# A change to a kernel

A Trainium2 kernel in Tile. Each change is traced through the code before it is run; then its result is given, and at the end why.

## The inputs

From the reference program:

~~~python
D_MODEL = 1024
BATCH = 1
SEQ = 512
DEPTH = 2
MLA_HEADS = 8
MLA_NOPE = 64
MLA_ROPE = 32
MLA_V = 64
MLA_Q_RANK = 256
MLA_KV_RANK = 128
ROPE_BASE = 10000.0
Q_BLOCK = 128
POS_MAX_OFFSET = 4096
MLSTM_HEADS = 4
MLSTM_DH = 64
MLSTM_CHUNK = 64
M_INIT = -1e30
SSD_HEADS = 4
SSD_HEADDIM = 64
SSD_GROUPS = 2
SSD_HPG = SSD_HEADS // SSD_GROUPS
SSD_STATE = 128
SSD_CONV = 5
SSD_CHUNK = 128
MLA_OUT = MLA_HEADS * MLA_V
MLSTM_W = MLSTM_HEADS * MLSTM_DH
SSD_INNER = SSD_HEADS * SSD_HEADDIM
MIX_WIDTH = MLA_OUT + MLSTM_W + SSD_INNER
SSD_CONV_DIM = SSD_INNER + 2 * SSD_GROUPS * SSD_STATE
IN_SIZES = (MLA_Q_RANK, MLA_KV_RANK, MLA_ROPE,
            MLSTM_W, MLSTM_W, MLSTM_W, MLSTM_W, 4 * MLSTM_HEADS,
            SSD_INNER, SSD_CONV_DIM, 2 * SSD_HEADS)
IN_WIDTH = sum(IN_SIZES)
N_GROUPS = 4
EXPERTS_PER_GROUP = 4
N_EXPERTS = N_GROUPS * EXPERTS_PER_GROUP
TOP_K = 2
D_EXPERT = 256
DEEPNORM_ALPHA = (2 * DEPTH) ** 0.25
DEEPNORM_BETA = (8 * DEPTH) ** -0.25
def setup_inputs(seed=0):
    out = dict(first_inputs(seed))
    for name, value in second_inputs(seed + 1).items():
        if name != "x":
            out[name + "_2"] = value
    return out
def setup_inputs(seed=0):
    import zlib
    import numpy as np
    out = dict(_drawn_inputs(seed))
    spreads = {}
    factors = {'mla_q_norm': 8.0,
     'mla_kv_norm': 8.0,
     'mlstm_norm': 6.533,
     'ssd_conv_b': 3.964,
     'ssd_d': 8.0,
     'ssd_norm': 4.462,
     'router_group_b': 5.733,
     'router_expert_b': 7.81}
    for name, (base, spread) in spreads.items():
        noise = np.random.default_rng([zlib.crc32(name.encode()), seed]).standard_normal(out[name].shape)
        drawn = base * np.exp(spread * noise) if base else spread * noise
        out[name] = __import__('jax').numpy.asarray(drawn.astype(out[name].dtype))
    for name, factor in factors.items():
        out[name] = (out[name] * factor).astype(out[name].dtype)
    return out
~~~

## The kernel

This version passes the check below. Parts that the changes do not touch are left out, as marked.

~~~python
import math
from contextlib import ExitStack
import numpy as np
import concourse.bass as bass
import concourse.tile as tile
from concourse import mybir
from concourse._compat import with_exitstack
from concourse.masks import make_identity
F32 = mybir.dt.float32
F16 = mybir.dt.float16
BF16 = mybir.dt.bfloat16
I32 = mybir.dt.int32
AF = mybir.ActivationFunctionType
ALU = mybir.AluOpType
AX = mybir.AxisListType
PSUM = bass.MemoryType.PSUM
DRAM = bass.MemoryType.DRAM
P = 128
T = 512
NT = 4
# ... lines 21 to 26 left out
NEXP = 16
# ... lines 28 to 35 left out
class Kern:
    EW = 6
    def __init__(self, ctx, tc, ap, out, tap=None):
        self.ctx, self.tc, self.nc, self.ap, self.out = ctx, tc, tc.nc, ap, out
        self.tap = tap or (lambda *a: None)
        p = lambda name, bufs, **k: ctx.enter_context(self.pool(name, bufs, **k))
        self.cst = p("cst", 1)
        self.wst = p("wst", 2)
        self.wsp = p("wsp", 4)
        self.xtp = p("xtp", 1)
        self.sm = p("sm", 2)
        self.ps = p("ps", 1, space=PSUM)
# ... lines 48 to 50 left out
    def pool(self, name, bufs=1, **k):
        return self.tc.tile_pool(name=name, bufs=bufs, reuse_waits="tile", **k)
    def acc(self, name="acc", tag=None):
        self.turn = not getattr(self, "turn", False)
# ... lines 55 to 60 stand in the diff
        nc, c = self.nc, self.cst
        self.idf = c.tile([P, P], F32, name="idf")
        make_identity(nc, self.idf)
# ... lines 64 to 81 left out
        nc.vector.tensor_copy(self.sel, sel.unsqueeze(2).to_broadcast([8, 8, P]))
    def wload(self, src, n, scale, pool=None, stage=None):
        nc = self.nc
        wsp = pool or self.wsp
        wst = self.wst
# ... lines 87 to 89 left out
        st = wst.tile([P, 2048], F32, tag="wst", name="wst", bufs=2)
        nc.sync.dma_start(st[:, :n], src)
        wh = wsp.tile([P, 2048], F16, tag="wh", name="wh")
        wl = wsp.tile([P, 2048], F16, tag="wl", name="wl")
        for a in range(0, n, 1024):
            b = min(n, a + 1024)
            nc.scalar.activation(wh[:, a:b], st[:, a:b], AF.Copy, scale=scale)
            nc.vector.scalar_tensor_tensor(wl[:, a:b], st[:, a:b], scale, wh[:, a:b],
                                           op0=ALU.mult, op1=ALU.subtract)
        return wh, wl
    def split(self, hi, lo, src, scale=1.0):
        nc = self.nc
        nc.scalar.activation(hi, src, AF.Copy, scale=scale)
        nc.vector.scalar_tensor_tensor(lo, src, scale, hi, op0=ALU.mult, op1=ALU.subtract)
# ... lines 104 to 108 left out
    def rsqrt(self, name, a, n):
        nc = self.nc
        y = self.sm.tile([P, 32], F32, tag="rs_y", name=name)[:, :n]
        q = self.sm.tile([P, 32], F32, tag="rs_q", name=name + "q")[:, :n]
        nc.vector.tensor_scalar(y.bitcast(I32), a.bitcast(I32), -0.5, float(0x5F3759DF),
                                op0=ALU.mult, op1=ALU.add)
        if n == 1:
            h = self.sm.tile([P, 1], F32, tag="rs_h", name=name + "h")
            nc.vector.tensor_scalar(h, a, -0.5, None, op0=ALU.mult)
        for _ in range(3):
            if n == 1:
                nc.vector.scalar_tensor_tensor(q, y, h, y, op0=ALU.mult, op1=ALU.mult)
            else:
                nc.vector.scalar_tensor_tensor(q, y, -0.5, y, op0=ALU.mult, op1=ALU.mult)
                nc.vector.tensor_tensor(q, q, a, op=ALU.mult)
            nc.vector.scalar_tensor_tensor(y, q, 1.5, y, op0=ALU.add, op1=ALU.mult)
        return y
    def xT_tiles(self, pool, tag):
        return [pool.tile([P, KD, T], F16, tag=tag + i, name=tag + i) for i in "hl"]
    def xT_tile(self, src, t, dst, scale):
        nc = self.nc
        ts = slice(t * P, (t + 1) * P)
        for g in range(2):
            ps = self.pso("xT")
# ... lines 133 to 137 left out
    def layernorm(self, x, src, u, g, b):
        nc = self.nc
        st = self.sm.tile([P, 2, 6], F32, name="ln_st")
        mv = self.sm.tile([P, 2], F32, name="ln_mv")
        for h in range(2):
            nc.vector.bn_stats(st[:, h, :], src[h])
        nc.vector.bn_aggr(mv, st.rearrange("p a b -> p (a b)"))
        a = self.sm.tile([P, 1], F32, name="ln_a")
        nc.vector.tensor_scalar(a, mv[:, 1:2], u * u, 1e-5, op0=ALU.mult, op1=ALU.add)
        for h in range(2):
            hs = slice(h * 512, (h + 1) * 512)
            nc.vector.scalar_tensor_tensor(x[:, hs], src[h], mv[:, 0:1], g[:, hs], op0=ALU.subtract, op1=ALU.mult)
        rs = self.rsqrt("ln_rs", a, 1)
        nc.vector.scalar_tensor_tensor(x, x, rs, b, op0=ALU.mult, op1=ALU.add)
# ... lines 152 to 160 left out
    def rms_x(self, pool, x, g):
# ... lines 162 to 164 left out
        nc.scalar.activation(xn, x, AF.Square, accum_out=a)
        nc.vector.tensor_scalar(a, a, 1.0 / D, 1e-6, op0=ALU.mult, op1=ALU.add)
        rs = self.rsqrt("xn_rs", a, 1)
        nc.vector.scalar_tensor_tensor(xn, x, rs, g, op0=ALU.mult, op1=ALU.mult)
# ... lines 169 to 182 left out
    def finish(self, nx, pool, t, x, g=None, scale=1.0):
# ... lines 184 to 192 left out
        if kind == "moe":
            xr = pool.tile([P, 2, D], F16, tag="xrow", name="xrow", bufs=2)
            nc.scalar.activation(xr[:, 0, :], x, AF.Copy)
            nc.gpsimd.tensor_tensor(xr[:, 1, :], x, xr[:, 0, :], op=ALU.subtract)
            nc.scalar.dma_start(nx["rows"][t * P:(t + 1) * P, :], xr.rearrange("p a d -> p (a d)"))
            xa = pool.tile([P, D], F32, tag="xa", name="xa", bufs=2)
# ... lines 199 to 206 left out
    def mix_part(self, pool, k, src):
        ps = self.pso("mixT")
        for t in range(NT):
            self.nc.tensor.transpose(ps[:, t * P:(t + 1) * P], src[:, t, :], self.idf)
        self.split(self.mT[0][:, k, :], self.mT[1][:, k, :], ps, AS)
    def proj_out(self, l, key, cur, nx, ln=None):
        nc, tc = self.nc, self.tc
        with self.pool("po", 1) as po:
# ... lines 215 to 220 left out
            for t in range(NT):
                x = po.tile([P, D], F32, tag="px", name="px", bufs=2)
                if ln is not None:
                    ps = [self.tm_gemm(m[0], m[1], ch[h], 512, t, "gO", res=(cur["xT"], h))
                          for h in range(2)]
                    self.layernorm(x, ps, u, lg, lb)
                else:
                    nc.scalar.dma_start(x, cur["res"][t * P:(t + 1) * P])
                    for h in range(2):
                        ps = self.tm_gemm(m[0], m[1], ch[h], 512, t, "gO")
# ... lines 231 to 236 left out
    def rope1_tables(self):
        nc, c = self.nc, self.c1
# ... lines 239 to 244 left out
        with self.pool("rp", 1) as rp:
# ... lines 246 to 254 left out
            nc.vector.tensor_scalar(nn, nn, magic, None, op0=ALU.subtract)
            c1 = 6.28125
            c2 = float(np.float32(int((2 * math.pi - c1) * 2 ** 21) / 2 ** 21))
            c3 = 2 * math.pi - c1 - c2
            for cc in (c1, c2, c3):
# ... lines 260 to 268 left out
            ps = self.pso("tabk")
# ... lines 270 to 272 left out
    def params1(self, l):
        nc, c = self.nc, self.p1
        pr = {}
        for name, n in (("gq", 2), ("gkv", 1), ("cw", 6 * 6)):
            pr[name] = c.tile([P, n], F32, name=name)
            nc.gpsimd.dma_start(pr[name], self.ap["p1_" + name][l])
        for name, n in (("gb", 24), ("alog", 8), ("mng", 256), ("sng", 256), ("sd", 4)):
            pr[name] = c.tile([P, n], F32, name=name)
            self.bcast_row(pr[name], self.ap["p1_" + name][l], n)
        return pr
    def tm_gemm(self, xh, xl, chunks, n, t, name, tag=None, res=None):
        ps = self.acc(name, tag)
        parts = [(wh, wl, k) for wh, wl, ks in chunks for k in range(ks)]
        for i, (wh, wl, k) in enumerate(parts):
            self.mm3(ps[:, :n], xh[:, i, t * P:(t + 1) * P], xl[:, i, t * P:(t + 1) * P],
                     wh[:, k * n:(k + 1) * n], wl[:, k * n:(k + 1) * n], i == 0, i == len(parts) - 1)
            if i == 0 and res is not None:
                (rh, rl), h = res
                for j in range(4):
                    c = slice(j * P, (j + 1) * P)
# ... lines 293 to 300 stand in the diff
                kk = k0 + k
                self.mm3(ps[:m, :], wh[:, k * n + c0:k * n + c0 + m], wl[:, k * n + c0:k * n + c0 + m],
                         xh[:, kk, :], xl[:, kk, :], kk == 0, kk == last)
            k0 += ks
        return ps
    def block1(self, l, cur):
        with ExitStack() as es:
            with self.pool("p1") as self.p1:
                with self.pool("p2", 2, side="right") as self.p2, self.pool("dr", 1, space=DRAM) as self.dr:
# ... lines 310 to 314 left out
    def mixer1(self, l, cur):
        p1 = self.p1
        pr = self.params1(l)
        xh, xl = cur["xT"]
# ... lines 319 to 324 left out
        cA = load("wA", None, 472)
        with r("la") as la:
            with r("qa") as self.qa:
                with r("gp") as self.gp:
                    pa = self.qa.tile([P, NT, 472], F32, name="pa")
# ... lines 330 to 336 stand in the diff
                        self.nc.scalar.activation(junk[:, :128], pa[:, t, 256:384], AF.Square,
                                                  accum_out=ss[:, 1, t:t + 1])
                    cD = load("wB", 2, 512)
                    cC = load("wB", 1, 512)
                    self.gates1(l, pr, pa)
                lat = self.mla_latents(la, pr, pa, ss)
            with r("qm") as qm, r("m1") as m1:
                with r("s1") as self.q1, r("s2") as s2:
                    sd = self.ssd_tiles()
# ... lines 346 to 358 stand in the diff
    def gates1(self, l, pr, pa):
        nc, p1 = self.nc, self.p1
        gr = self.gp.tile([P, NT, 24], F32, name="gr")
        nc.vector.tensor_tensor(gr, pa[:, :, 448:472], pr["gb"].unsqueeze(1).to_broadcast([P, NT, 24]),
# ... lines 363 to 367 left out
        z = self.gp.tile([P, NT, 16], F32, name="gz")
# ... lines 369 to 381 left out
        nc.scalar.activation(pr["alog"], pr["alog"], AF.Exp)
# ... lines 383 to 387 left out
        for j, g in ((1, 2), (3, 3)):
            nc.vector.scalar_tensor_tensor(
                mt[:, :, 32 * j:32 * j + 4], sp[:, :, 4 * g:4 * g + 4], -1.0,
                pr["alog"][:, 4 * (g - 2):4 * (g - 2) + 4].unsqueeze(1).to_broadcast([P, NT, 4]),
# ... lines 392 to 399 left out
        for nm, src in (("rowL", mt), ("rowI", mi)):
            ps = self.pso(nm)
# ... lines 402 to 406 left out
        L, I = rows
        cs_ = self.gp.tile([P, T], F32, name="cs")
        if not hasattr(self, "segf"):
            self.segf = self.c1.tile([P, T], F32, name="segf")
# ... lines 411 to 418 left out
        nc.vector.tensor_tensor(ub, I, cs_, op=ALU.subtract)
# ... lines 420 to 428 left out
        fr, br = slice(0, 32), slice(64, 96)
        cme = self.sm.tile([P, NT], F32, name="cme")
        dc = self.sm.tile([P, NT], F32, name="dc")
# ... lines 432 to 435 left out
        nc.vector.tensor_tensor(dc[fr, 1:4], cme[fr, 0:3], cme[fr, 1:4], op=ALU.subtract)
        nc.vector.tensor_tensor(dc[br, 0:3], cme[br, 1:4], cme[br, 0:3], op=ALU.subtract)
        for q, e_ in ((32, 127), (96, 0)):
            r = slice(q, q + 32)
            tot = c3[r, :, e_:e_ + 1]
            nc.vector.tensor_copy(dc[r], tot[:, :, 0])
            nc.vector.tensor_tensor(u3[r], tot.to_broadcast([32, NT, P]), c3[r], op=ALU.subtract)
# ... lines 443 to 452 left out
        nc.vector.tensor_tensor(w3[fr, 1:4], n3[fr, 1:4], cme[fr, 0:3].unsqueeze(2).to_broadcast([32, 3, P]),
                                op=ALU.add)
        nc.vector.tensor_tensor(w3[br, 0:3], n3[br, 0:3], cme[br, 1:4].unsqueeze(2).to_broadcast([32, 3, P]),
# ... lines 456 to 460 left out
        nc.vector.tensor_tensor(we.rearrange("p (c i) -> p c i", c=NT), u3,
                                cme.unsqueeze(2).to_broadcast([P, NT, P]), op=ALU.subtract)
# ... lines 463 to 465 left out
        nc.vector.tensor_tensor(
            dd, self.idf.rearrange("p (q r) -> p q r", q=4)[:, :, :4].unsqueeze(3).to_broadcast([P, 4, 4, NT]),
            dc.unsqueeze(1).unsqueeze(1).to_broadcast([P, 4, 4, NT]), op=ALU.mult)
        ones = self.gp.tile([P, P], F32, name="ones")
        nc.gpsimd.memset(ones, 1.0)
        ps = self.pso("decb")
# ... lines 472 to 474 left out
        self.ubc = p1.tile([P, NT, P], F32, name="ubc")
        self.wec = p1.tile([P, NT, 4, 4], F32, name="wec")
# ... lines 477 to 483 stand in the diff
                nc.scalar.activation(self.ubc, ps.rearrange("p (t f) -> p t f", t=NT), AF.Copy)
            elif i == 1:
# ... lines 486 to 488 left out
    def mla_latents(self, la, pr, pa, ss):
        nc, p1 = self.nc, self.qa
# ... lines 491 to 493 left out
        rs = self.rsqrt("mla_rs", a.rearrange("p a b -> p (a b)"), 8)
# ... lines 495 to 502 left out
        for t in range(NT):
            nc.scalar.activation(pa[:, t, 0:256], pa[:, t, 0:256], AF.Copy, scale=rs[:, t:t + 1])
            nc.scalar.activation(pa[:, t, 256:384], pa[:, t, 256:384], AF.Copy, scale=rs[:, 4 + t:5 + t])
        cq = [la.tile([P, 2, T], F16, name="cq%d" % i) for i in range(2)]
        ckv = [la.tile([P, 1, T], F16, name="ckv%d" % i) for i in range(2)]
        krh = [la.tile([P, T], F16, name="krh%d" % i) for i in range(2)]
        gs = p1.tile([P, 3], F32, name="gs")
# ... lines 510 to 516 stand in the diff
            if j < 2:
                self.split(cq[0][:, j], cq[1][:, j], ps, gs[:, j:j + 1])
            elif j == 2:
# ... lines 520 to 523 left out
    def mla(self, p1, l, lat):
        nc, p2 = self.nc, self.p2
# ... lines 526 to 529 left out
        for t in range(NT):
            ps = self.acc("gV")
# ... lines 532 to 537 left out
        def project(g):
            mx = p2.tile([P, NT, HG], F32, name="mx")
            for i, h in enumerate(range(g * HG, (g + 1) * HG)):
# ... lines 541 to 547 stand in the diff
                    nc.gpsimd.tensor_copy(K[h][j][64:128], krh[j][64:128])
                if h % 2 == 0:
                    kps = self.fm_gemm(ckv[0], ckv[1], wkv, 1024, h * 64, P, "gK")
                self.split(K[h][0][0:64], K[h][1][0:64], kps[64 * (h % 2):64 * (h % 2) + 64],
                           1.0 / WS_UKV)
                for t in range(NT):
                    ps = self.acc("sM")
                    nc.tensor.matmul(ps, Q[h][0][:, t * P:(t + 1) * P], K[h][0], start=True, stop=True)
                    nc.vector.tensor_reduce(mx[:, t, i:i + 1], ps, axis=AX.X, op=ALU.max)
            return self.max_rows(mx, HG)
        mrow = project(0)
        for g in range(8 // HG):
            nrow = project(g + 1) if (g + 1) * HG < 8 else None
            for i, h in enumerate(range(g * HG, (g + 1) * HG)):
                pt = self.softmax_T(
                    lambda s, ps, st: [
                        self.mm3(ps, K[h][0][:, s * P:(s + 1) * P], K[h][1][:, s * P:(s + 1) * P],
                                 Q[h][0], Q[h][1], True, False),
                        nc.tensor.matmul(ps, self.sel[:HG, i, :], mrow[:HG], start=False, stop=True)],
                    scale, [0] * NT, v[0] is None)
                o = self.pso("o")
# ... lines 569 to 575 stand in the diff
            mrow = nrow
    def max_rows(self, mx, n):
        nc = self.nc
        nc.vector.tensor_scalar(mx, mx, -1.0 / 256, None, op0=ALU.mult)
        ps = self.pso("mxT")
        for t in range(NT):
            nc.tensor.transpose(ps[:n, t * P:(t + 1) * P], mx[:, t, :], self.idf)
        mrow = self.p2.tile([8, T], F16, tag="mrow", name="mrow")
        nc.scalar.activation(mrow[:n], ps[:n], AF.Copy)
        return mrow
    def ptile(self, name="pt"):
        return self.ptp.tile([P, T], F32, tag=name, name=name, bufs=self.npt[name != "pt"])
    def softmax_T(self, scores, scale, starts, halves):
        nc, out = self.nc, []
        for s in range(NT):
# ... lines 591 to 593 left out
            e = self.ptile("pe" if halves else "pt")
            nc.scalar.activation(e[:, c:], ps[:, c:], AF.Exp, scale=scale / (AS * AS))
            if halves:
                hl = self.ptile().bitcast(F16).rearrange("p (a t) -> p a t", a=2)
                nc.scalar.activation(hl[:, 0, c:], e[:, c:], AF.Copy)
                nc.vector.tensor_tensor(hl[:, 1, c:], e[:, c:], hl[:, 0, c:], op=ALU.subtract)
# ... lines 600 to 622 left out
    def pv(self, out, terms):
        mm = self.nc.tensor.matmul
        for i, (p, b, v) in enumerate(terms):
            bs, first, last = slice(b * P, (b + 1) * P), i == 0, i == len(terms) - 1
# ... lines 627 to 632 left out
    def norm_out(self, o, stride, dv, dst):
        nc = self.nc
        o3 = o[:, :NT * stride].rearrange("p (t d) -> p t d", t=NT)
        r = self.sm.tile([P, NT, 1], F32, tag="rcp", name="rcp")
        nc.vector.reciprocal(r, o3[:, :, dv:dv + 1])
        nc.vector.tensor_tensor(dst, o3[:, :, :dv], r.to_broadcast([P, NT, dv]), op=ALU.mult)
    def ssd_tiles(self):
        p1 = self.q1
        return {"bc": p1.tile([P, 4, T], F32, name="bc"), "bt": p1.tile([P, 2, NT, P], F32, name="bt"),
                "xs": p1.tile([P, NT, 256], F32, name="xs"),
                "sz": p1.tile([P, NT, 256], F32, name="sz")}
    def ssd_conv(self, b, pr, xh, xl, cC, cD, sd, u):
# ... lines 645 to 653 stand in the diff
        nc.scalar.activation(xp[:, 2:T + 2], ps, AF.Copy, scale=u)
        y = p1.tile([P, T], F32, tag="cvy", name="cvy", bufs=1)
        nc.scalar.activation(y, xp[:, 0:T], AF.Identity, scale=cw[:, b, 0:1], bias=cw[:, b, 5:6])
# ... lines 657 to 668 stand in the diff
            if b < 2:
                nc.scalar.activation(sd["xs"][:, :, b * P:(b + 1) * P], p3, AF.Copy, scale=0.5)
            else:
                nc.scalar.activation(sd["bt"][:, b - 2], p3, AF.Copy)
# ... lines 673 to 679 stand in the diff
                    self.mm3(ps[:, :256], xh[:, kk, t * P:(t + 1) * P], xl[:, kk, t * P:(t + 1) * P],
                             wh[:, k * 512:k * 512 + 256], wl[:, k * 512:k * 512 + 256], kk == 0, kk == 7)
            th = p2.tile([P, 256], F32, tag="zth", name="zth")
            nc.scalar.activation(th, ps[:, :256], AF.Tanh, scale=0.5 * u)
            nc.vector.scalar_tensor_tensor(sz[:, t, :], th, 1.0, ps[:, :256], op0=ALU.add, op1=ALU.mult)
    def decays(self, pool, rows, h, q):
        nc = self.nc
        e = pool.tile([P, 2, NT, P], F32, tag="dk", name="dk", bufs=2)
        nc.sync.dma_start(e.rearrange("p d c i -> p (d c i)"),
                          rows[h:h + 1].rearrange("h d t -> h (d t)").partition_broadcast(P))
        for d_, m in enumerate((self.m_lt, self.m_gt)):
            nc.gpsimd.tensor_tensor(e[:, d_], e[:, d_], m.unsqueeze(1).to_broadcast([P, NT, P]), op=ALU.add)
# ... lines 692 to 695 left out
    def blocks(self, lhs, rhs):
        ps = self.pss("diag")
        for t in range(NT):
            ts = slice(t * P, (t + 1) * P)
# ... lines 700 to 703 left out
    def ssd_core(self, s2, m1, g, pr, sd, u):
        nc, p1, p2, dt = self.nc, self.q1, self.p2, self.dt
        bc, bt, xs, sz = (sd[k] for k in ("bc", "bt", "xs", "sz"))
        gc = slice(g * P, (g + 1) * P)
        B, C = bc[:, g], bc[:, 2 + g]
        xg = xs[:, :, gc].rearrange("p t (e d) -> p t e d", e=2)
        wd = s2.tile([P, NT, 2, 2], F32, name="wd")
        xw = s2.tile([P, NT, 2, P], F32, tag="xw", name="xw")
        for d_ in range(2):
            nc.vector.tensor_tensor(wd[:, :, d_], self.wec[:, :, 2 * d_ + 1, 2 * g:2 * g + 2],
                                    dt[:, :, 4 * d_ + 2 * g:4 * d_ + 2 * g + 2], op=ALU.mult)
            t3 = slice(d_, d_ + 3)
            nc.vector.tensor_tensor(xw[:, t3, d_].rearrange("p t (e d) -> p t e d", e=2), xg[:, t3],
# ... lines 717 to 723 stand in the diff
                nc.tensor.matmul(ps[:, c:c + n], bt[:, g, t], xw[:, t, a:b].rearrange("p d n -> p (d n)"),
                                 start=True, stop=True)
# ... lines 726 to 732 stand in the diff
            nc.scalar.activation(st[:, ts[0], d_], U[ts[0] - step, d_], AF.Copy)
            for t in ts[1:]:
                for e in range(2):
                    ec = slice(64 * e, 64 * e + 64)
                    nc.vector.scalar_tensor_tensor(
# ... lines 738 to 743 stand in the diff
            h = 2 * g + e
            dk = self.decays(m1, self.d_nc[1], h, 1)
            w = dk[:, 0]
            nc.vector.tensor_tensor(w, w, dt[:, :, h:h + 1].to_broadcast([P, NT, P]), op=ALU.mult)
# ... lines 748 to 750 left out
            pe = s2.tile([P, T], F32, tag="spe", name="spe", bufs=2)
# ... lines 752 to 756 left out
        for e in range(2):
            h = 2 * g + e
            xv = xs[:, :, h * 64:(h + 1) * 64]
# ... lines 760 to 769 stand in the diff
                nc.tensor.matmul(ps[:, c:c + n], C[:, t * P:(t + 1) * P],
                                 st[:, t, a:b].rearrange("p d n -> p (d n)"), start=True, stop=True)
                r = self.flo[:, t, 2 * a + 1:2 * b:2, 2 * g:2 * g + 2]
                nc.vector.tensor_tensor(ti[:, t, a:b].rearrange("p d (e n) -> p d e n", e=2),
                                        ps[:, c:c + n].rearrange("p (d e n) -> p d e n", d=b - a, e=2),
                                        r.unsqueeze(3).to_broadcast([P, b - a, 2, 64]), op=ALU.mult)
# ... lines 776 to 779 left out
        a = self.sm.tile([P, NT], F32, tag="ssda", name="ssda")
        for t in range(NT):
            sq = p2.tile([P, P], F32, tag="dg", name="ssq")
            nc.scalar.activation(sq, yg[:, t], AF.Square, accum_out=a[:, t:t + 1])
        nc.vector.tensor_scalar(a, a, 1.0 / 128, 1e-6, op0=ALU.mult, op1=ALU.add)
        rs = self.rsqrt("ssd_rs", a, NT)
# ... lines 786 to 817 stand in the diff
            self.qs = p1.tile([P, 2, T], F32, tag="mqs", name="mqs", bufs=2)
            for j in range(2):
                nc.sync.dma_start(self.qs[64 * j:64 * j + 64].rearrange("p d t -> p (d t)"),
                                  self.d_wi[h + j:h + j + 1].rearrange("h d t -> h (d t)").partition_broadcast(64))
            for d_ in range(2):
                ts = slice(P * (1 - d_), P * (4 - d_))
                nc.vector.tensor_tensor(self.qs[:, d_, ts], self.qs[:, d_, ts], q[i][:, ts], op=ALU.mult)
            self.mst = p1.tile([P, NT, 2, 66], F32, tag="mst", name="mst", bufs=2)
        vw = p1.tile([P, NT, 2, 66], F32, tag="vw", name="vw", bufs=1)
        for d_ in range(2):
# ... lines 828 to 834 stand in the diff
            nc.tensor.matmul(ps[:, c:c + n], kt[:, i, t], vw[:, t, a:b].rearrange("p d n -> p (d n)"),
                             start=True, stop=True)
            for d_ in range(a, b):
                U[t, d_] = ps[r, c:c + 66]
                c += 66
        for d_ in range(2):
            ts = (1, 2, 3) if d_ == 0 else (2, 1, 0)
            step = 1 if d_ == 0 else -1
            nc.scalar.activation(self.mst[r, ts[0], d_], U[ts[0] - step, d_], AF.Copy)
            for t in ts[1:]:
                nc.vector.scalar_tensor_tensor(self.mst[r, t, d_], self.mst[r, t - step, d_],
                                               self.dec[r, 2 * d_, h, t - step:t - step + 1], U[t - step, d_],
                                               op0=ALU.mult, op1=ALU.add)
        dk = self.decays(p1, self.d_nc[0], h, 0)
        ps = self.blocks(k[i][r], q[i][r])
        for d_ in range(2):
            e = dk[:, d_].rearrange("p c i -> p (c i)")
            nc.vector.tensor_tensor(e, ps, e, op=ALU.mult)
            o = self.pso("lo")
            for t in range(NT):
                inter = self.DST[t][0] <= d_ < self.DST[t][1]
                c = slice(t * 66, t * 66 + 65)
# ... lines 857 to 861 left out
            den = self.sm.tile([P, NT, 1], F32, tag="den", name="den")
            nc.vector.tensor_scalar(den, o3[:, :, 64:65], -1.0, None, op0=ALU.mult)
            nc.vector.tensor_tensor(den, den, o3[:, :, 64:65], op=ALU.max)
# ... lines 865 to 895 stand in the diff
        nc.vector.tensor_scalar(self.tri, self.m_gt, 0.0, None, op0=ALU.is_lt)
        self.ones_h = c.tile([P, P], F16, name="ones_h")
# ... lines 898 to 907 left out
    def first_max(self, mp, v, name):
# ... lines 909 to 912 left out
        rev = self.rev4.unsqueeze(1).to_broadcast([P, NT, 4])
        nc.vector.tensor_reduce(m, v, axis=AX.X, op=ALU.max)
        nc.vector.tensor_tensor(oh, v, m.to_broadcast([P, NT, 4]), op=ALU.is_equal)
        nc.vector.tensor_tensor(oh, oh, rev, op=ALU.mult)
        nc.vector.tensor_reduce(k, oh, axis=AX.X, op=ALU.max)
        nc.vector.tensor_tensor(oh, oh, k.to_broadcast([P, NT, 4]), op=ALU.is_equal)
        return oh, m
    def moe(self, l, cur):
        nc, tc = self.nc, self.tc
        with ExitStack() as es:
            mp = es.enter_context(self.pool("mp", 1))
            m2 = es.enter_context(self.pool("m2", 2))
            xh, xl = cur["xT"]
# ... lines 926 to 933 left out
            ps = self.pso("rlog")
            for t in range(NT):
                for k in range(KD):
                    self.mm3(ps[:, 20 * t:20 * t + 20], xh[:, k, t * P:(t + 1) * P], xl[:, k, t * P:(t + 1) * P],
                             wrh[:, k], wrl[:, k], k == 0, k == KD - 1)
            lg = mp.tile([P, NT, 20], F32, name="lg")
            nc.vector.scalar_tensor_tensor(lg, ps[:, :80].rearrange("p (t e) -> p t e", t=NT),
                                           1.0 / (AS * WS_IN), rb.unsqueeze(1).to_broadcast([P, NT, 20]),
# ... lines 942 to 944 left out
            nc.vector.tensor_tensor(ge, lg[:, :, 0:4], gm.to_broadcast([P, NT, 4]), op=ALU.subtract)
            nc.scalar.activation(ge, ge, AF.Exp)
            gp = mp.tile([P, NT, 1], F32, name="gp")
            nc.vector.tensor_reduce(gp, ge, axis=AX.X, op=ALU.add)
            nc.vector.reciprocal(gp, gp)
            sel = mp.tile([P, NT, 4], F32, name="esel")
            tmp = mp.tile([P, NT, 4], F32, name="etmp")
            for g in range(4):
                dst = sel if g == 0 else tmp
                nc.vector.tensor_tensor(dst, lg[:, :, 4 + 4 * g:8 + 4 * g],
                                        oh[:, :, g:g + 1].to_broadcast([P, NT, 4]), op=ALU.mult)
                if g:
                    nc.vector.tensor_tensor(sel, sel, tmp, op=ALU.add)
            o1, e1 = self.first_max(mp, sel, "e1")
            s2 = mp.tile([P, NT, 4], F32, name="s2")
            nc.vector.scalar_tensor_tensor(s2, o1, NEG, sel, op0=ALU.mult, op1=ALU.add)
            o2, e2 = self.first_max(mp, s2, "e2")
            w2 = mp.tile([P, NT, 1], F32, name="w2")
            w1 = mp.tile([P, NT, 1], F32, name="w1")
            nc.vector.tensor_tensor(w2, e2, e1, op=ALU.subtract)
# ... lines 965 to 969 left out
            nc.vector.tensor_tensor(s2, o1, o2, op=ALU.add)
            nc.vector.tensor_tensor(o1, o1, w1.to_broadcast([P, NT, 4]), op=ALU.mult)
            nc.vector.tensor_tensor(o2, o2, w2.to_broadcast([P, NT, 4]), op=ALU.mult)
# ... lines 973 to 976 left out
            for g in range(4):
                og = oh[:, :, g:g + 1].to_broadcast([P, NT, 4])
                nc.vector.tensor_tensor(msk[:, :, 4 * g:4 * g + 4], s2, og, op=ALU.mult)
                nc.vector.tensor_tensor(cmb[:, :, 4 * g:4 * g + 4], o1, og, op=ALU.mult)
            nc.vector.tensor_copy(mskh, msk)
            ps = self.pso("pos")
# ... lines 983 to 1017 left out
            chunks = [(e, i) for e in range(NEXP) for i in range(3)]
# ... lines 1019 to 1050 left out
            def front(e):
# ... lines 1052 to 1056 left out
                for i in range(2):
                    pt = self.pso("xgT", F16, 1024)
# ... lines 1059 to 1092 left out
        ps = self.acc("gu", "acc")
# ... lines 1094 to 1099 left out
    def expert_out(self, m2, ps, dn, c, put):
        nc = self.nc
        us = 1.0 / (AS * WS_IN)
        th = m2.tile([P, 256], F32, tag="eth", name="eth")
# ... lines 1104 to 1106 left out
        pt = self.pss("hT")
# ... lines 1108 to 1151 left out
    def mix2(self, l, cur):
        nc, b1 = self.nc, self.b1
        xh, xl = cur["xT"]
# ... lines 1155 to 1197 left out
        def dput(h, ot):
            i, m = divmod(h, 2)
            for half, o in enumerate(ot):
# ... lines 1201 to 1203 left out
                if m == 0 and half == 0:
                    self.mo = b1.tile([P, NT, P], F32, tag="mo", name="mo")
# ... lines 1206 to 1213 left out
            if m == 1:
                d = self.mo
                a = self.sm.tile([P, NT], F32, tag="dss", name="dss")
                sq = self.p2.tile([P, P], F32, tag="dsq", name="dsq", bufs=1)
# ... lines 1218 to 1220 left out
                rs = self.rsqrt("d_rs", a, NT)
# ... lines 1222 to 1234 left out
    def put_head(self, k, h, o):
        if h % 2 == 0:
            self.mo = self.b1.tile([P, NT, P], F32, tag="mo", name="mo")
# ... lines 1238 to 1240 left out
    def diff_lambda(self, l):
# ... lines 1242 to 1245 left out
        pr = b1.tile([P, 2, 64], F32, name="lpp")
# ... lines 1247 to 1250 left out
        nc.vector.tensor_reduce(s, pr, axis=AX.X, op=ALU.add)
# ... lines 1252 to 1269 left out
    def heads_T(self, src, tag, name, bufs):
        nc = self.nc
        o = self.p2.tile([P, 2, T], F16, tag=tag, name=name, bufs=bufs)
        pt = self.pso(name + "p", F16, 1024)
# ... lines 1274 to 1278 left out
    def qk_heads(self, xh, xl, ch, tab, norm, all_q, u):
        nc, p2 = self.nc, self.p2
        ra = p2.tile([P, 2, NT, 4, 64], F32, tag="ra", name="ra", bufs=2)
        st = p2.tile([P, 2, NT, 4, 128], F16, tag="qst", name="qst", bufs=1)
        ss = self.sm.tile([P, 2, NT, 4], F32, tag="qkss", name="qkss")
        for t in range(NT):
            ps = self.tm_gemm(xh, xl, ch, 512, t, "gqk", "acc")
            self.rope(ra[:, :, t], ps, tab, t, 2, 4)
            if norm:
                sq = p2.tile([P, 512], F32, tag="rsq", name="rsq")
                nc.scalar.activation(sq, ps, AF.Square, scale=u)
                nc.vector.tensor_reduce(ss[:, :, t], sq.rearrange("p (a h d) -> p a h d", a=2, h=4),
                                        axis=AX.X, op=ALU.add)
        if norm:
            s_ = ss.rearrange("p a t h -> p (a t h)")
            nc.vector.tensor_scalar(s_, s_, 1.0 / 64, 1e-6, op0=ALU.mult, op1=ALU.add)
            rs = self.rsqrt("qk_rs", s_, 32)
# ... lines 1296 to 1326 left out
    def idx_key(self, xh, xl, ch, tab, u, iw):
        nc, p2 = self.nc, self.p2
        st = p2.tile([P, NT, 2, 128], F16, tag="lst", name="ist", bufs=1)
# ... lines 1330 to 1337 left out
        nc.scalar.activation(hi, ra.unsqueeze(2).to_broadcast([P, NT, 2, 64]), AF.Copy, scale=sc)
# ... lines 1339 to 1341 left out
    def idx_scores(self, iq, ik, iw):
        nc, p2 = self.nc, self.p2
# ... lines 1344 to 1377 left out
    def attend(self, qk, nh, v, vs, mask, put):
        nc, p2 = self.nc, self.p2
# ... lines 1380 to 1394 left out
        for h in range(nh):
# ... lines 1396 to 1407 left out
            pt = self.softmax_T(scores, scale, [s * P for s in range(NT)], vs[h] >= v[3])
# ... lines 1409 to 1418 left out
    def ffn2(self, l, cur):
        nc, tc = self.nc, self.tc
        with ExitStack() as es:
# ... lines 1422 to 1425 left out
            xh, xl = cur["xT"]
            us = 1.0 / (AS * WS_IN)
            for c in range(11):
                ch = [self.wload(self.ap["w_gu2"][l, c, h], 2048, WS_IN) + (4,) for h in range(2)]
                for j in range(2):
# ... lines 1431 to 1433 left out
                    th = f2.tile([P, T], F32, tag="fth", name="fth")
# ... lines 1435 to 1492 left out
def prepare(inp):
# ... lines 1494 to 1504 left out
    cq,ckv,kr,mq,mk,mv,mo,mg,sz,sx,sd=[np.arange(off[j],off[j+1]) for j in range(11)]
# ... lines 1506 to 1539 left out
    mq,mk,mv,dq,dk,dv,sq,sk,sv,iq,ik,iw=[np.arange(o2[j],o2[j+1]) for j in range(12)]
# ... lines 1541 to 1570 left out
~~~

## The check

Each version is built for the chip and then run in the instruction-level simulator with its race detector on. The run must end, and the outputs must be finite and agree with the reference within bounds. A version can fail by a data race, a semaphore race, a deadlock, NaN or inf, wrong values, a read of memory that it has not written, or a refusal by the build. The simulator fills memory that was never written with NaN and refuses most reads of bytes that still belong to an earlier tile. Tile gives a tile its slot at its first write; tiles of one tag take their slots in the order in which the code first writes them, while other ready work may be reordered; a deadlock over slots is found when the kernel is built.

## Change 1, to the kernel above

~~~diff
--- before.py
+++ after.py
@@ -55,6 +55,8 @@
         return self.ps.tile([P, 512], F32, tag=tag or ("acc" if self.turn else "acm"), name=name, bufs=2)
     def pss(self, name="pss"):
         return self.ps.tile([P, 512], F32, tag="s", name=name, bufs=2)
+    def psx(self, name="psx"):
+        return self.ps.tile([P, 512], F32, tag="acm", name=name, bufs=2)
     def pso(self, name="pso", dt=F32, n=512):
         return self.ps.tile([P, n], dt, tag="o", name=name, bufs=2)
     def consts(self):
@@ -293,8 +295,8 @@
                     self.mm3(ps[:, c], rh[:, 4 * h + j, t * P:(t + 1) * P], rl[:, 4 * h + j, t * P:(t + 1) * P],
                              self.al[0], self.al[1], False, False)
         return ps
-    def fm_gemm(self, xh, xl, chunks, n, c0, m, name):
-        ps = self.acc(name)
+    def fm_gemm(self, xh, xl, chunks, n, c0, m, name, tag=None):
+        ps = self.acc(name, tag)
         k0, last = 0, sum(c[2] for c in chunks) - 1
         for wh, wl, ks in chunks:
             for k in range(ks):
@@ -330,7 +332,7 @@
                     ss = p1.tile([P, 2, NT], F32, name="ss")
                     junk = self.gp.tile([P, 256], F32, tag="g4", name="junk")
                     for t in range(NT):
-                        ps = self.tm_gemm(xh, xl, cA, 472, t, "gA")
+                        ps = self.tm_gemm(xh, xl, cA, 472, t, "gA", "acc")
                         self.nc.scalar.activation(pa[:, t, :], ps[:, :472], AF.Copy, scale=u)
                         self.nc.scalar.activation(junk[:, :256], pa[:, t, 0:256], AF.Square,
                                                   accum_out=ss[:, 0, t:t + 1])
@@ -346,13 +348,20 @@
                     for b in (2, 4, 0, 3, 5, 1):
                         self.ssd_conv(b, pr, xh, xl, cC, cD, sd, u)
                     self.ssd_gate(xh, xl, cC, sd, u)
-                    for g in range(2):
-                        self.ssd_core(s2, m1, g, pr, sd, u)
+                    c0, c1 = (self.ssd_core(s2, m1, g, pr, sd, u) for g in range(2))
+                    for c in (c0, c1, c0, c1, c0, c1, c0, c1):
+                        next(c, None)
                 cE = load("wB", 3, 512)
                 cB = load("wB", 0, 512)
                 ml = self.mlstm_proj(qm, pr, xh, xl, cE, cB, u)
+                mo = [self.p2.tile([P, NT, P], F32, tag="mo", name="mo", bufs=2) for i in range(2)]
+                og = ml[-1]
                 for h in range(4):
-                    self.mlstm_head(m1, h, *ml)
+                    self.mlstm_head(m1, h, mo[h // 2], *ml)
+                    if h > 1:
+                        (self.mlstm_norm(0, mo[0], og) if h == 2 else self.mix_part(p1, 4, mo[0]))
+                self.mlstm_norm(1, mo[1], og)
+                self.mix_part(p1, 5, mo[1])
                 with r("ml") as p:
                     self.ptp, self.npt = p, (6, 2)
                     self.mla(p, l, lat)
@@ -477,7 +486,7 @@
         self.flo = p1.tile([P, NT, 4, 4], F32, name="flo")
         quad = lambda x: x.rearrange("p (t q r) -> p t q r", t=NT, q=4)[:, :, :, :4]
         for i, src in enumerate((ub, we, mm_)):
-            ps = self.pso("colT")
+            ps = self.psx("colT")
             for t in range(NT):
                 nc.tensor.transpose(ps[:, t * P:(t + 1) * P], src[:, t * P:(t + 1) * P], self.idf)
             if i == 0:
@@ -510,7 +519,7 @@
         nc.vector.tensor_scalar(gs[:, 0:2], pr["gq"], AS, None, op0=ALU.mult)
         nc.vector.tensor_scalar(gs[:, 2:3], pr["gkv"], AS, None, op0=ALU.mult)
         for j in range(4):
-            ps = self.pso("cT")
+            ps = self.psx("cT")
             for t in range(NT):
                 src = kr[:, t, :] if j == 3 else pa[:, t, j * P:(j + 1) * P]
                 nc.tensor.transpose(ps[:, t * P:(t + 1) * P], src, self.idf)
@@ -541,7 +550,7 @@
                 Q[h] = [p1.tile([P, T], F16, tag="mq%d" % i, name="mlaq%d" % i, bufs=4) for i in range(2)]
                 K[h] = [p1.tile([P, T], F16, tag="mk%d" % i, name="mlak%d" % i, bufs=4) for i in range(2)]
                 ps = self.fm_gemm(cq[0], cq[1], wq, 1024, h * P, P, "gQ")
-                tmp = p2.tile([P, T], F32, tag="tmp", name="qtmp", bufs=3)
+                tmp = p2.tile([P, T], F32, tag="tmp", name="qtmp", bufs=2)
                 nc.vector.tensor_tensor(tmp, ps, self.tab, op=ALU.mult)
                 self.split(Q[h][0], Q[h][1], tmp, 1.0 / WS_UQ)
                 for j in range(2):
@@ -569,7 +578,7 @@
                 for t in range(NT):
                     self.pv(o[:, t * 66:t * 66 + 65], [(pt[s], t, self.value(v, s, h)) for s in range(NT)])
                 if h % 2 == 0:
-                    mx_ = p2.tile([P, T], F32, tag="tmp", name="mo", bufs=3).rearrange("p (t d) -> p t d", t=NT)
+                    mx_ = p2.tile([P, NT, P], F32, tag="mo", name="mo", bufs=2)
                 self.norm_out(o, 66, 64, mx_[:, :, 64 * (h % 2):64 * (h % 2) + 64])
                 if h % 2:
                     self.mix_part(p1, h // 2, mx_)
@@ -645,9 +654,9 @@
         nc, p1, p2 = self.nc, self.q1, self.p2
         cw = pr["cw"].rearrange("p (b k) -> p b k", b=6)
         if b < 2:
-            ps = self.fm_gemm(xh, xl, cC, 512, 256 + b * P, P, "gx")
+            ps = self.fm_gemm(xh, xl, cC, 512, 256 + b * P, P, "gx", "acc")
         else:
-            ps = self.fm_gemm(xh, xl, cD, 512, (b - 2) * P, P, "gBC")
+            ps = self.fm_gemm(xh, xl, cD, 512, (b - 2) * P, P, "gBC", "acc")
         xp = p1.tile([P, T + 4], F32, tag="cvx", name="cvx", bufs=2)
         nc.gpsimd.memset(xp[:, 0:2], 0.0)
         nc.gpsimd.memset(xp[:, T + 2:T + 4], 0.0)
@@ -657,12 +666,12 @@
         for k in range(1, 5):
             nc.vector.scalar_tensor_tensor(y, xp[:, k:k + T], cw[:, b, k:k + 1], y,
                                            op0=ALU.mult, op1=ALU.add)
-        th = p2.tile([P, T], F32, tag="tmp", name="cvt", bufs=3)
+        th = p2.tile([P, T], F32, tag="tmp", name="cvt", bufs=2)
         nc.scalar.activation(th, y, AF.Tanh, scale=0.5)
         dst = y if b < 2 else sd["bc"][:, b - 2]
         nc.vector.scalar_tensor_tensor(dst, th, 1.0, y, op0=ALU.add, op1=ALU.mult)
         if b < 4:
-            pt = self.pso("xsT")
+            pt = self.psx("xsT")
             for t in range(NT):
                 nc.tensor.transpose(pt[:, t * P:(t + 1) * P], dst[:, t * P:(t + 1) * P], self.idf)
             p3 = pt.rearrange("p (t f) -> p t f", t=NT)
@@ -673,7 +682,7 @@
     def ssd_gate(self, xh, xl, cC, sd, u):
         nc, p2, sz = self.nc, self.p2, sd["sz"]
         for t in range(NT):
-            ps = self.acc("gz")
+            ps = self.acc("gz", "acc")
             for c, (wh, wl, ks) in enumerate(cC):
                 for k in range(ks):
                     kk = 4 * c + k
@@ -717,7 +726,7 @@
                                     wd[:, t3, d_].unsqueeze(3).to_broadcast([P, 3, 2, 64]), op=ALU.mult)
         U = {}
         for half in range(2):
-            ps, c = self.pso("ssU"), 0
+            ps, c = self.psx("ssU"), 0
             for t in (2 * half, 2 * half + 1):
                 a, b = self.SRC[t]
                 n = (b - a) * P
@@ -726,7 +735,7 @@
                 for d_ in range(a, b):
                     U[t, d_] = ps[:, c:c + P]
                     c += P
-        st = s2.tile([P, NT, 2, P], F32, name="sst")
+        st = s2.tile([P, NT, 2, P], F32, tag="sst", name="sst", bufs=2)
         for d_ in range(2):
             ts = (1, 2, 3) if d_ == 0 else (2, 1, 0)
             step = 1 if d_ == 0 else -1
@@ -738,6 +747,7 @@
                         st[:, t, d_, ec], st[:, t - step, d_, ec],
                         self.dec[:, 2 * d_ + 1, 2 * g + e, t - step:t - step + 1], U[t - step, d_][:, ec],
                         op0=ALU.mult, op1=ALU.add)
+        yield
         ps = self.blocks(B, C)
         o = self.pso("so")
         for e in range(2):
@@ -760,10 +770,11 @@
             nc.vector.scalar_tensor_tensor(xv, xv, pr["sd"][:, h:h + 1],
                                            o.rearrange("p (t e d) -> p t e d", t=NT, e=2)[:, :, e],
                                            op0=ALU.mult, op1=ALU.add)
+        yield
         yg = xs[:, :, gc]
         ti = s2.tile([P, NT, 2, P], F32, tag="xw", name="sti")
         for half in range(2):
-            ps, c = self.pso("ssI"), 0
+            ps, c = self.psx("ssI"), 0
             for t in (2 * half, 2 * half + 1):
                 a, b = self.DST[t]
                 n = (b - a) * P
@@ -786,32 +797,34 @@
         for t in range(NT):
             nc.vector.scalar_tensor_tensor(yg[:, t], yg[:, t], rs[:, t:t + 1], pr["sng"][:, gc],
                                            op0=ALU.mult, op1=ALU.mult)
+        yield
         self.mix_part(p1, 6 + g, yg)
     def mlstm_proj(self, p1, pr, xh, xl, cE, cB, u):
         nc = self.nc
         q, k = [], []
         kt = p1.tile([P, 2, NT, P], F32, name="mkt")
         for i in range(4):
-            ps = self.fm_gemm(xh, xl, cE, 512, i * P, P, "gE")
+            ps = self.fm_gemm(xh, xl, cE, 512, i * P, P, "gE", "acc")
             x = p1.tile([P, T], F32, name="ml%d" % i)
             nc.scalar.activation(x, ps, AF.Copy, scale=u if i < 2 else u / 8.0)
             (q if i < 2 else k).append(x)
             if i >= 2:
-                pt = self.pso("mkT")
+                pt = self.psx("mkT")
                 for t in range(NT):
                     nc.tensor.transpose(pt[:, t * P:(t + 1) * P], x[:, t * P:(t + 1) * P], self.idf)
                 nc.scalar.activation(kt[:, i - 2], pt.rearrange("p (t f) -> p t f", t=NT), AF.Copy)
         v = p1.tile([P, NT, 4, 66], F32, name="mv")
         nc.gpsimd.memset(v[:, :, :, 64:66], 1.0)
         og = p1.tile([P, NT, 256], F32, name="og")
+        mng = pr["mng"]
+        nc.vector.tensor_scalar(mng, mng, 0.5, None, op0=ALU.mult)
         for t in range(NT):
-            ps = self.tm_gemm(xh, xl, cB, 512, t, "gvo")
+            ps = self.tm_gemm(xh, xl, cB, 512, t, "gvo", "acc")
             nc.scalar.activation(v[:, t, :, 0:64], ps[:, 0:256].rearrange("p (h d) -> p h d", h=4), AF.Copy, scale=u)
             nc.scalar.activation(og[:, t, :], ps[:, 256:512], AF.Tanh, scale=0.5 * u)
-        mng = p1.tile([P, 256], F32, name="mngh")
-        nc.vector.tensor_scalar(mng, pr["mng"], 0.5, None, op0=ALU.mult)
-        return q, k, kt, v, og, mng
-    def mlstm_head(self, p1, h, q, k, kt, v, og, mng):
+            nc.vector.scalar_tensor_tensor(og[:, t, :], og[:, t, :], 1.0, mng, op0=ALU.add, op1=ALU.mult)
+        return q, k, kt, v, og
+    def mlstm_head(self, p1, h, mo, q, k, kt, v, og):
         nc, p2 = self.nc, self.p2
         i, r = h // 2, slice(64 * (h % 2), 64 * (h % 2) + 64)
         if h % 2 == 0:
@@ -828,7 +841,7 @@
             t3 = slice(d_, d_ + 3)
             nc.vector.tensor_tensor(vw[:, t3, d_], v[:, t3, h],
                                     self.wec[:, t3, 2 * d_, h:h + 1].to_broadcast([P, 3, 66]), op=ALU.mult)
-        ps, c, U = self.pso("mlU"), 0, {}
+        ps, c, U = self.psx("mlU"), 0, {}
         for t in range(NT):
             a, b = self.SRC[t]
             n = (b - a) * 66
@@ -865,31 +878,29 @@
             nc.vector.tensor_tensor(den, den, self.flo[:, :, 2 * d_, h:h + 1], op=ALU.max)
             nc.vector.reciprocal(den, den)
             if d_ == 0:
-                if h % 2 == 0:
-                    self.mo = p2.tile([P, T], F32, tag="tmp", name="mo", bufs=3).rearrange("p (t d) -> p t d", t=NT)
-                hs = self.mo[:, :, 64 * (h % 2):64 * (h % 2) + 64]
+                hs = mo[:, :, 64 * (h % 2):64 * (h % 2) + 64]
                 nc.vector.tensor_tensor(hs, o3[:, :, :64], den.to_broadcast([P, NT, 64]), op=ALU.mult)
             else:
                 tmp = p2.tile([P, NT, 64], F32, tag="ltmp", name="ltmp", bufs=1)
                 nc.vector.tensor_tensor(tmp, o3[:, :, :64], den.to_broadcast([P, NT, 64]), op=ALU.mult)
                 nc.vector.tensor_tensor(hs, hs, tmp, op=ALU.add)
-        mu = self.sm.tile([P, NT], F32, tag="lmu", name="lmu")
-        va = self.sm.tile([P, NT], F32, tag="lva", name="lva")
-        nc.vector.tensor_reduce(mu, hs, axis=AX.X, op=ALU.add)
+    def mlstm_norm(self, i, mo, og):
+        nc, p2 = self.nc, self.p2
+        m4 = mo.rearrange("p t (e d) -> p t e d", e=2)
+        mu = self.sm.tile([P, NT, 2], F32, tag="lmu", name="lmu")
+        va = self.sm.tile([P, NT, 2], F32, tag="lva", name="lva")
+        nc.vector.tensor_reduce(mu, m4, axis=AX.X, op=ALU.add)
         nc.vector.tensor_scalar(mu, mu, 1.0 / 64, None, op0=ALU.mult)
-        nc.vector.tensor_tensor(hs, hs, mu.unsqueeze(2).to_broadcast([P, NT, 64]), op=ALU.subtract)
+        nc.vector.tensor_tensor(m4, m4, mu.unsqueeze(3).to_broadcast([P, NT, 2, 64]), op=ALU.subtract)
         for t in range(NT):
-            sq = p2.tile([P, 64], F32, tag="lsq", name="lsq")
-            nc.scalar.activation(sq, hs[:, t], AF.Square, accum_out=va[:, t:t + 1])
+            for e in range(2):
+                sq = p2.tile([P, 64], F32, tag="lsq", name="lsq")
+                nc.scalar.activation(sq, m4[:, t, e], AF.Square, accum_out=va[:, t, e:e + 1])
+        va = va.rearrange("p t e -> p (t e)")
         nc.vector.tensor_scalar(va, va, 1.0 / 64, 1e-5, op0=ALU.mult, op1=ALU.add)
-        rs = self.rsqrt("ml_rs", va, NT)
-        hc = slice(64 * h, 64 * h + 64)
-        for t in range(NT):
-            nc.vector.scalar_tensor_tensor(hs[:, t], hs[:, t], rs[:, t:t + 1], mng[:, hc],
-                                           op0=ALU.mult, op1=ALU.mult)
-        nc.vector.scalar_tensor_tensor(hs, og[:, :, hc], 1.0, hs, op0=ALU.add, op1=ALU.mult)
-        if h % 2:
-            self.mix_part(p1, 4 + h // 2, self.mo)
+        rs = self.rsqrt("ml_rs", va, 2 * NT).rearrange("p (t e) -> p t e", t=NT)
+        nc.vector.tensor_tensor(m4, m4, rs.unsqueeze(3).to_broadcast([P, NT, 2, 64]), op=ALU.mult)
+        nc.vector.tensor_tensor(mo, mo, og[:, :, P * i:P * i + P], op=ALU.mult)
     def moe_consts(self):
         nc, c = self.nc, self.c1
         self.tri = c.tile([P, P], F16, name="tri")
~~~

### Trace

1. The diff, hunk by hunk.
 - `psx`: new PSUM helper, tag "acm", bufs 2, [P,512] F32.
 - `fm_gemm`: gains `tag=None`, passed to `acc`.
 - `gA`: tag "acc".
 - mixer1: `ssd_core` becomes two interleaved generators; two `mo` tiles (p2, tag "mo", bufs 2); the norm and transpose of the mLSTM move out of the head.
 - `colT`, `cT`, `xsT`, `ssU`, `ssI`, `mkT`, `mlU`: from tag "o" to "acm".
 - `qtmp`, `cvt`: tag "tmp" bufs 3 to 2; MLA's `mx_` moves to "mo".
 - `gx`, `gBC`, `gz`, `gE`, `gvo`: tag "acc".
 - `sst`: tag "sst", bufs 2.
 - Three `yield` lines in `ssd_core`.
 - `mlstm_proj`: `pr["mng"]` halved in place; `og` becomes (tanh+1)*mng; `mngh` goes.
 - `mlstm_head` takes `mo`; new `mlstm_norm` works on two heads at once.

2. PSUM banks. The tags are "acc", "acm", "s" and "o", each with bufs=2 and 2 KiB per tile (512 F32; `pso` with F16 and 1024 columns is also 2 KiB). That is 4*2 = 8 banks, and the Trainium skill's PSUM page gives 8 banks of 2 KiB. `psx` reuses "acm" with the same shape and bufs, so no bank is added.

3. `acc` parity. `self.turn = not ...` runs on each `acc` call, tagged or not, and `psx` does not touch it. The calls are the same in number as before, so untagged users (`gV`, `gQ`, `gK`, `sM`) see the same alternation. In MLA, `kps` is held from even h to odd h. Between them come four `sM`, one `gQ`; those of the same tag use the tag's other slot, and each is drained by a reduce or multiply before the next needs it. No `psx` call is printed in `mla`. Closed.

4. Positional arguments. `tm_gemm(..., t, name, tag=None, res=None)`: "gA", "acc" puts the string in `tag`. `fm_gemm(..., m, name, tag=None)`: "gx", "acc" likewise. `gQ` and `gK` omit it. `self.acc("gz", "acc")` matches `acc(name, tag)`. Legal.

5. Generator trips. `c0, c1 = (self.ssd_core(...) for g in range(2))` unpacks two unstarted generators with g=0 and g=1 bound. There are three yields, so four `next` calls each; the tuple has eight entries, four per generator, and the fourth returns None through the default. `mix_part(p1, 6 + g, yg)` after the third yield runs for both. Does any segment go unrun? No. All run inside `with r("s2")`, before the pools close.

6. Tiles live across a yield. Trip order: A0 A1 B0 B1 C0 C1 D0 D1.
 - `wd`, `xw`: written and read in A only. A1's `xw` waits for A0's matmuls, which do not depend on A1.
 - `U`: views of two `psx` tiles; A needs both halves at once for `st`, and "acm" has two slots. A1's `ssU` waits on A0's copies and multiply-adds. No cycle.
 - `st`: written in A, read in C by `st[:, t, a:b]`. Two are live between A1 and C0. With one slot A1 would wait on C0, but `bufs=2` holds both. Closed by that line.
 - `sti` shares tag "xw": first written in C0, after A1's `xw`, whose last printed reader is A1's matmul. C1's `ti` waits on C0's consumers, printed before C1 apart from lines 776 to 779, which also belong to C0.
 - `ps` of `blocks`, `so`, `dk`, `spe`: all within B as printed; `spe` bufs=2 for e=0,1, and B1 waits on B0's readers.
 - `rs` (tag "rs_y", sm, bufs 2) and `ssda`: made and read in C before the yield.

7. Shared `xs` and `U` data. B0 writes `xv`, columns 64h for h=0,1, that is 0:128. A1 reads `xg` on 128:256 and precedes B0 anyway. C0 changes 0:128, D0 transposes 0:128. Does A0 read `xs` before B0 adds the skip? Yes, A0 comes first as in the old order. `st[:, 0, 0]` and `st[:, 3, 1]` are not written; C uses only `a:b = self.DST[t]`, and that access is unaltered.

8. `mo` in mixer1. Both `tile()` calls come before any write; slots go out at first write, `mo[0]` in head 0 and `mo[1]` in head 2. Trips:
 - h=0,1: `mo[0]` columns 0:64 and 64:128 written by `d_ == 0`, then added to by `d_ == 1`.
 - h=2: head writes `mo[1]` 0:64, then `mlstm_norm(0, mo[0], og)`.
 - h=3: `mo[1]` 64:128, then `mix_part(p1, 4, mo[0])`.
 - after: norm 1, `mix_part(p1, 5, mo[1])`.
 Each half is full before its norm reads it, and the indices 4 and 5 equal the old `4 + h // 2`. MLA's `mx_` then waits for release of these two, whose last readers precede. It is rewritten per head pair, so at most two are live.

9. `mlstm_head` signature. The call passes `m1, h, mo[h // 2], *ml` with ml = (q, k, kt, v, og): eight arguments for p1, h, mo, q, k, kt, v, og. `ml[-1]` is `og`. No printed line still uses `self.mo` or `mng` in the head.

10. Arithmetic. Old: (hs-mu)*rs*(0.5*mng), then (tanh+1) times it. New: `og` = (tanh+1)*(0.5*mng), then `m4*rs`, then `mo*og[:, :, P*i:P*i+P]`. Same product. Columns 128i to 128i+127 are heads 2i and 2i+1, matching `hc`. Could `pr["mng"]` be halved twice? `params1` makes and loads it in each `mixer1`, and `mlstm_proj` is called once there. The in-place write follows the load through Tile's tracking of the tile, and the write to `og` precedes `mlstm_norm`.

11. New shapes. `m4` is [P,4,2,64]; `tensor_reduce` over X gives [P,4,2] = `mu`. `mu.unsqueeze(3)` broadcasts to [P,4,2,64], three free dims. `accum_out=va[:, t, e:e + 1]` is [P,1], and all eight are written. `va` flattens to [P,8]; `rsqrt` with n=8 takes its else branch, `q` and `a` both [P,8], within the 32-column tile. The result rearranges to [P,4,2] and broadcasts. All operands are SBUF F32 starting at partition 0, so the Trainium skill's VectorE hazard of two inputs in different quadrants does not arise.

12. `psx` evacuation. Consumers are ScalarE activations and VectorE ops with one PSUM input: `U[...]` with `st` in SBUF, `ps[:, c:c+n]` with `self.flo` in SBUF. The Trainium skill's limit of one PSUM tensor input for VectorE is kept. Two accumulation groups never share a live bank, since each tile is a whole bank.

13. Tag "tmp" with bufs=2. Printed users are `cvt` and `qtmp`, each consumed shortly after its write, with no tile kept over the next two allocations. The long-lived user, `mo`, has left the tag. Other users of the tag in left-out lines cannot be seen.

14. p2: "tmp" loses 2 KiB, "mo" gains 4 KiB, net +2 KiB. s2: a second `sst` at 4*2*128*4 = 4096 B. qm: `mngh` frees 1 KiB. The total cannot be formed, as other pool tiles are left out.

15. Weighing. The riskiest new access is the C0 read of `st` after A1 has made its own; `bufs=2` on "sst" closes it. Next is the "acm" sharing, closed by every printed holder draining without needing a later tile. What remains is a net growth of about 5 KiB in a total that cannot be added up. The forecast is that the kernel passes.

Verdict before the run: it passes the check (chance of passing: 84 in 100).

### Result

The version passed the check.

## Why change 1 passed

A near version deadlocked:

~~~text
DeadlockException: Deadlock detected!
Tile sst_1029 (needed by I-1030, InstActivation from kernel.py::742) is waiting for a slot of tag 'sst' (without tag= or offset=, a tile's tag is its name) of pool 's2' (bufs=1); all of that tag's slots are held by sst_1006.
Tile ssI_1149 (needed by I-1150, InstMatmult from kernel.py::781) is waiting for a slot of tag 'acm' of pool 'ps' (bufs=2); all of that tag's slots are held by ssU_1023, ssU_1026.
Tile dk_1667 (needed by I-1668, InstDMACopy from kernel.py::697) is waiting for a slot of tag 'dk' (without tag= or offset=, a tile's tag is its name) of pool 'm1' (bufs=2); all of that tag's slots are held by dk_1535, dk_1598.
[cut]
~~~

From that version to this one:

~~~diff
--- before.py
+++ after.py
@@ -736,5 +736,5 @@
                     U[t, d_] = ps[:, c:c + P]
                     c += P
-        st = s2.tile([P, NT, 2, P], F32, name="sst")
+        st = s2.tile([P, NT, 2, P], F32, tag="sst", name="sst", bufs=2)
         for d_ in range(2):
             ts = (1, 2, 3) if d_ == 0 else (2, 1, 0)
~~~

The easiest break was the overlap of the two `ssd_core` generators. In the order of `for c in (c0, c1, c0, c1, c0, c1, c0, c1)`, group 1 writes its states `st` before group 0 resumes after its second `yield` and reads its own in the `ssI` matmuls. Two `sst` tiles are therefore live at once, and `tag="sst", name="sst", bufs=2` gives each a slot.

The near version differs only in that line, and its message shows the cycle. `sst_1029` waits for the one slot, held by `sst_1006`. That slot comes free only after group 0's `ssI` matmuls. `ssI_1149` waits for tag "acm", whose two slots are held by `ssU_1023` and `ssU_1026`. By their ids and the code order these are likely group 1's, and they are drained by the copies and multiply-adds that write `sst_1029`. Moving `ssU` and `ssI` to `psx` put both on that one tag. The `dk_1667` line is likely work stuck behind this cycle.

The deciding rule comes in its first two parts from the check's text: a tile takes its slot at its first write, and tiles of one tag go in code order; the third part is that a slot stays held until the last access to its tile, read or write, has finished. With the second `sst` slot, group 1's states are written, both `ssU` tiles drain, and `ssI` gets its banks.

On a chip. No chip run of this version is shown, and a pass in the simulator leaves that open.

The trace in hindsight. The forecast was right. Step 6 decided it: two `st` live between A1 and C0, held by `bufs=2`. It did not trace the return edge, from `ssI` through "acm" to group 1's `ssU`.

Step 12 is false in "Two accumulation groups never share a live bank": each `ssU` bank takes two matmuls with `start=True, stop=True`, and `mlU` takes four, in separate columns, each group closed at once.

Step 15 is false in "every printed holder draining without needing a later tile": `ssU` drains only into `sst`, first written after it, which is the edge that deadlocked.

Steps 13 and 14 left other users of "tmp" and the space total open because of left-out lines; the pass settles both for the build and simulator.

To carry over. When generators interleave stages that used to run in sequence, count for each tag the tiles live across every yield, and follow each wait through shared PSUM tags as well, since the drain of one tile may need a slot that only a later stage releases.
